# A change to a kernel

A Trainium2 kernel in raw Bass. Each change is traced through the code before it is run; then its result is given, and at the end why.

## The inputs

From the reference program:

~~~python
D_MODEL = 1024
BATCH = 1
SEQ = 512
DEPTH = 2
DEC_BATCH = 1
DEC_SEQ = 64
PAST_LEN = 1024
CHUNK = 64
MIX = D_MODEL
A_HEADS = 8
A_KV_HEADS = 2
A_HEAD_DIM = (MIX // 2) // A_HEADS
WINDOW = 128
WINDOW_CHUNKS = WINDOW // CHUNK
ROPE_THETA = 500000.0
ROPE_DIM = A_HEAD_DIM // 4
M_HEADS = 4
M_HEAD_DIM = (MIX // 2) // M_HEADS
D_FF = 4 * D_MODEL
NORM_EPS = 1e-6
NEG = -1e30
A_Q = A_HEADS * A_HEAD_DIM
A_KV = A_KV_HEADS * A_HEAD_DIM
M_W = M_HEADS * M_HEAD_DIM
IN_COLS = A_Q + 2 * A_KV + 4 * M_W + 2 * M_HEADS
kernel_name = 'hymba_mlstm_swa_sink_streaming_step'
_drawn_inputs = setup_inputs
def setup_inputs(seed: int = 0) -> dict:
    key = jax.random.key(seed)
    ks = jax.random.split(key, 20)
    f32 = jnp.float32
    nrm = lambda k, s: jax.random.normal(k, s, dtype=f32)
    gate_b = jnp.concatenate([
        0.1 * nrm(ks[9], (DEPTH, M_HEADS)),
        jnp.linspace(3.0, 6.0, M_HEADS, dtype=f32)[None, :] + 0.1 * nrm(ks[10], (DEPTH, M_HEADS))], axis=-1)
    return {
        'x_prompt': nrm(ks[0], (BATCH, SEQ, D_MODEL)),
        'x_sample': nrm(ks[1], (DEC_BATCH, DEC_SEQ, D_MODEL)),
        'cache_k': nrm(ks[2], (DEPTH, DEC_BATCH, WINDOW, A_KV_HEADS, A_HEAD_DIM)),
        'cache_v': nrm(ks[3], (DEPTH, DEC_BATCH, WINDOW, A_KV_HEADS, A_HEAD_DIM)),
        'state_C': 0.1 * nrm(ks[4], (DEPTH, DEC_BATCH, M_HEADS, M_HEAD_DIM, M_HEAD_DIM)),
        'state_n': 0.1 * nrm(ks[5], (DEPTH, DEC_BATCH, M_HEADS, M_HEAD_DIM)),
        'state_m': 0.5 * nrm(ks[6], (DEPTH, DEC_BATCH, M_HEADS)),
        'norm1_g': 1.0 + 0.02 * nrm(ks[7], (DEPTH, D_MODEL)),
        'w_in': nrm(ks[8], (DEPTH, D_MODEL, IN_COLS)) * D_MODEL ** -0.5,
        'gate_b': gate_b,
        'attn_sink': 0.5 * nrm(ks[11], (DEPTH, A_HEADS)),
        'mnorm_g': 1.0 + 0.02 * nrm(ks[12], (DEPTH, M_W)),
        'w_out': nrm(ks[13], (DEPTH, MIX, D_MODEL)) * MIX ** -0.5,
        'norm2_g': 1.0 + 0.02 * nrm(ks[14], (DEPTH, D_MODEL)),
        'w_up': nrm(ks[15], (DEPTH, D_MODEL, D_FF)) * D_MODEL ** -0.5,
        'w_down': nrm(ks[16], (DEPTH, D_FF, D_MODEL)) * D_FF ** -0.5,
        'final_g': 1.0 + 0.02 * nrm(ks[17], (D_MODEL,)),
    }
def setup_inputs(seed=0):
    import zlib
    import numpy as np
    out = dict(_drawn_inputs(seed))
    spreads = {}
    factors = {'attn_sink': 8.0, 'mnorm_g': 5.29, 'final_g': 8.245, 'norm2_g': 2.972}
    for name, (base, spread) in spreads.items():
        noise = np.random.default_rng([zlib.crc32(name.encode()), seed]).standard_normal(out[name].shape)
        drawn = base * np.exp(spread * noise) if base else spread * noise
        out[name] = __import__('jax').numpy.asarray(drawn.astype(out[name].dtype))
    for name, factor in factors.items():
        out[name] = (out[name] * factor).astype(out[name].dtype)
    return out
~~~

## The kernel

This version passes the check below. Parts that the changes do not touch are left out, as marked.

~~~python
from contextlib import ExitStack
import concourse.bass as bass
from concourse import mybir
F32 = mybir.dt.float32
F32R = mybir.dt.float32r
ALU = mybir.AluOpType
ACT = mybir.ActivationFunctionType
AX = mybir.AxisListType
P = 128
DM = 1024
KT = DM // P
SEQ, DEC = 512, 64
T = SEQ + DEC
HALF = T // 2
DEPTH = 2
L = 64
# ... lines 17 to 19 left out
WIN = 128
AH, AG, AD = 8, 2, 64
# ... lines 22 to 29 left out
FF = 4 * DM
GROUPS = FF // DM
EPS = 1e-6
A_SCALE = float(AD) ** -0.5
K_SCALE = float(MD) ** -0.5
ROPE_DIM = AD // 4
# ... lines 36 to 42 left out
S_MLP = 31
SLOTS = S_MLP + GROUPS * KT
TILES = SLOTS + 8
# ... lines 46 to 51 left out
def constants():
# ... lines 53 to 56 left out
    half = ROPE_DIM // 2
# ... lines 58 to 82 left out
def hymba_step(nc, inputs, outs):
    (x_prompt, x_sample, cache_k, cache_v, state_C, state_n, state_m, norm1_g, w_in, gate_b,
     attn_sink, mnorm_g, w_out, norm2_g, w_up, w_down, final_g, const) = inputs
    (y_prompt, y_sample, p_k, p_v, p_C, p_n, p_m, s_k, s_v, s_C, s_n, s_m) = outs
    with ExitStack() as ctx:
        def sem(name):
            return ctx.enter_context(nc.semaphore(name))
# ... lines 90 to 101 left out
        xg = place("xg", [P, KT, T], where=top[0])
# ... lines 103 to 105 left out
        hid_h = place("hid_h", [P, KT, T], F32R)
        hl_off = top[0]
        hid_l = place("hid_l", [P, KT, T], F32R)
# ... lines 109 to 121 left out
        rms = place("rms", [P, T])
        ssum = place("ssum", [P, T])
        tmp_off = top[0]
        tmp = [place(f"tmp{i}", [P, T]) for i in range(3)]
        sqr = tmp[2]
        stage = place("stage", [P, 2, KT * 2 * P])
        w_hi = place("w_hi", [P, 2, KT * P], F32R)
        w_lo = place("w_lo", [P, 2, KT * P], F32R)
# ... lines 130 to 132 left out
        ident, ones = io[:, 0:P], io[:, P:2 * P]
# ... lines 134 to 137 left out
        last_sq = place("last_sq", [P, T], where=xl_off)
# ... lines 139 to 172 left out
        eps_col = small[:, 0:1]
        sink_c = [small[:, 8 + AJ * l:8 + AJ * (l + 1)] for l in range(DEPTH)]
        nsink_c = [small[:, 16 + AJ * l:16 + AJ * (l + 1)] for l in range(DEPTH)]
        bi_c = [small[0:MH, 24 + l:25 + l] for l in range(DEPTH)]
        ms_c = [small[0:MH, 26 + l:27 + l] for l in range(DEPTH)]
        bf_c = [small[32:32 + MH, 24 + l:25 + l] for l in range(DEPTH)]
        att_s = small[:, 32:64]
        def gain(n, k):
            r = 2 * DEPTH if n == 2 * DEPTH else n // 2 + (DEPTH if n % 2 else 0)
            return gains[:, r * KT + k:r * KT + k + 1]
        psum = ctx.enter_context(nc.psum_tensor("psum", [P, 8, 512], F32))
        acc = [psum[:, 2 * i:2 * i + 2, 0:HALF] for i in range(2)]
# ... lines 185 to 191 left out
        s_hi, s_lo = sem("s_hi"), sem("s_lo")
        s_gz = sem("s_gz")
        s_tile = sem("s_tile")
        s_evac = sem("s_evac")
# ... lines 196 to 201 left out
        s_r0 = sem("s_r0")
        s_sum, s_ss, s_rms = sem("s_sum"), sem("s_ss"), sem("s_rms")
# ... lines 204 to 221 left out
        s_dn = sem("s_dn")
        s_tv, s_vev, s_tk, s_kev, s_wv = sem("s_tv"), sem("s_vev"), sem("s_tk"), sem("s_kev"), sem("s_wv")
        s_e, s_ex, s_swp, s_sw, s_nd = sem("s_e"), sem("s_ex"), sem("s_swp"), sem("s_sw"), sem("s_nd")
        s_bc, s_qw, s_nq, s_nm = sem("s_bc"), sem("s_qw"), sem("s_nq"), sem("s_nm")
        s_dsq, s_hsq, s_em, s_mx = sem("s_dsq"), sem("s_hsq"), sem("s_em"), sem("s_mx")
        s_nu, s_nn, s_u, s_st = sem("s_nu"), sem("s_nn"), sem("s_u"), sem("s_st")
        s_ssm, s_s2, s_rs, s_hm, s_hmh, s_hmd = (sem("s_ssm"), sem("s_s2"), sem("s_rs"), sem("s_hm"), sem("s_hmh"),
# ... lines 229 to 234 stand in the diff
            return s if s < S_WOA else (S_WOA + 2 * (s - S_WOA) if s < S_MLP else s + 8)
        def end_tile(g):
            return TILES * (g // SLOTS) + tile_of(g % SLOTS + 1)
        landed, got = {}, [0, 0]
        for n in range(PAIRS * DEPTH):
            got[n % 2] += 16 * {2: 4, 3: 4, 12: 2, 13: 2}.get(n % PAIRS, 1)
            landed[n] = got[n % 2]
        fills = {}
        def plan_fills(kind, first, end, steps, counts, at_last):
            u = first
            for c in range(steps):
                for i, n in enumerate(at_last if c == steps - 1 else counts):
# ... lines 247 to 271 left out
        def x_ready(n, k):
# ... lines 273 to 275 left out
            return s_evac, TILES * l + (S_WOA + 8 if second else TILES - 8) + k + 1
# ... lines 277 to 284 left out
        def pair_cols(p):
            return slice(p * P, p * P + rows(p))
# ... lines 287 to 301 left out
        def _(sp):
            sp.dma_start(io[:], const[:, C_ID:C_ID + 2 * P]).then_inc(s_const, 16)
            zf = z[:, :, :].rearrange("p a t -> p (a t)")
            sp.dma_start(zf[0:DEC, 4 * DM:5 * DM], x_sample[0]).then_inc(s_xsin, 16)
            xp = zf[:, 0:4 * DM].rearrange("p (t c) -> p t c", t=4)
            def load_x(q):
                rows2, cols = slice(q % 2 * 2, q % 2 * 2 + 2), slice(q // 2 * 512, (q // 2 + 1) * 512)
                sp.dma_start(xp[:, rows2, cols], x_prompt[0, q % 2 * 2 * P:(q % 2 + 1) * 2 * P, cols].rearrange(
# ... lines 310 to 312 left out
            sp.wait_ge(s_xsin, 16)
            for l in range(DEPTH):
                for p in range(S_MLP // 2 + 1):
                    n = PAIRS * l + p
                    if p >= 2:
                        sp.wait_ge(s_lo, SLOTS * l + 2 * (p - 2) + 1)
                    elif l:
                        sp.wait_ge(s_lo, SLOTS * l - 2 + 2 * p)
                    dst = stage[:, n % 2, :]
                    if p == 0:
                        sp.dma_start(dst[:, 0:KT * P].rearrange("p (k c) -> p k c", k=KT),
# ... lines 324 to 327 left out
                    elif p in (2, 3):
                        d5 = dst.rearrange("p (k q g c) -> p k q g c", k=KT, q=2, g=AG)
                        for q in range(2):
                            for g in range(AG):
                                col = g * AJ * AD + (2 * (p - 2) + q) * AD
                                sp.dma_start(d5[:, :, q, g, :], w_in[l, :, col:col + AD].rearrange(
                                    "(k p) c -> p k c", p=P)).then_inc(s_ld[n % 2], 16)
                    elif p < 12:
                        col = COL_K if p == 1 else (COL_MK, COL_MQ, COL_MO, COL_MV)[(p - 4) // 2] + (p % 2) * 2 * P
                        sp.dma_start(dst.rearrange("p (k c) -> p k c", k=KT),
                                     w_in[l, :, col:col + 2 * P].rearrange("(k p) c -> p k c", p=P)).then_inc(s_ld[n % 2], 16)
                        if n == 1:
                            sp.dma_start(rstage[:], const[:, C_R:C_R + R_COLS]).then_inc(s_rc, 16)
                    else:
                        cols = slice((p % 2) * 4 * P, (p % 2 + 1) * 4 * P)
                        d3 = dst.rearrange("p (k c) -> p k c", k=AJ)
                        if p < 14:
                            for g in range(AG):
                                sp.dma_start(d3[g * AD:(g + 1) * AD], w_out[l, g * AJ * AD:(g + 1) * AJ * AD, cols].rearrange(
                                    "(j p) c -> p j c", p=AD)).then_inc(s_ld[n % 2], 16)
                        else:
                            sp.dma_start(d3, w_out[l, AQ:, cols].rearrange("(k p) c -> p k c", p=P)).then_inc(s_ld[n % 2], 16)
                slot_m = SLOTS * l + S_MLP
                with sp.Fori(0, GROUPS) as g:
                    for pi in range(4):
                        if pi < 2:
                            sp.wait_ge(s_lo, slot_m - 2 + 8 * g + 2 * pi)
                        else:
                            sp.wait_ge(s_uw, 4 * (UP * l + 4 * g + pi - 2) + 4)
                        sp.dma_start(raw_of(pi), w_up[l, :, bass.ds(g * DM + pi * 2 * P, 2 * P)].rearrange(
                            "(k p) c -> p k c", p=P)).then_inc(s_ld[pi % 2], 16)
                    for d in range(4):
                        if d < 2:
                            sp.wait_ge(s_uw, 4 * (UP * l + 4 * g + d + 2) + 4)
                        else:
# ... lines 363 to 372 stand in the diff
            chain = [0]
            def link(ins):
                chain[0] += 1
                ins.then_inc(s_pool, 1)
                pool.wait_ge(s_pool, chain[0])
            def squares(n):
                if n:
                    pool.wait_ge(s_ss, n)
                tiles = (KT if n < 2 * DEPTH else KT - 1) if n else 3
                for k in range(tiles):
                    pool.wait_ge(*x_ready(n, k))
                    if k == 0:
                        link(nc.gpsimd.tensor_tensor(ssum[:], x[:, k, :], x[:, k, :], ALU.mult))
                    else:
                        link(nc.gpsimd.tensor_tensor(sqr[:], x[:, k, :], x[:, k, :], ALU.mult))
                        last = nc.gpsimd.tensor_tensor(ssum[:], ssum[:], sqr[:], ALU.add)
                        if k < tiles - 1:
                            link(last)
                last.then_inc(s_sum, 1)
            squares(0)
            for l in range(DEPTH):
                for p in range(NP):
# ... lines 395 to 400 left out
                    nc.gpsimd.tensor_tensor(wsv[0:r, :, 0:MD], vtok[0:r], w.to_broadcast([r, MH, MD]), ALU.mult).then_inc(s_wv, 1)
                    if p:
                        pool.wait_ge(s_nq, (NP - 1) * l + p)
                        nc.gpsimd.tensor_tensor(nq[0:r, :, 0:r], nq[0:r, :, 0:r], sw[0:r, :, 0:r], ALU.add).then_inc(s_dn, 1)
                squares(2 * l + 2)
        @block.scalar
        def _(act):
            chain = [0]
            def link(ins):
                chain[0] += 1
                ins.then_inc(s_act, 1)
                act.wait_ge(s_act, chain[0])
            A = nc.scalar.activation
            zf = z[:, :, :].rearrange("p a t -> p (a t)")
            def split(g):
                if g >= SLOTS * DEPTH:
                    return
                l, s = g // SLOTS, g % SLOTS
                n = PAIRS * l + (s + 1) // 2
                act.wait_ge(s_ld[n % 2], landed[n])
                if g >= 2:
                    act.wait_ge(s_tile, end_tile(g - 2))
                if s == 0:
                    act.wait_ge(s_gz, 2)
                    A(w_hi[:, g % 2, :].rearrange("p (k a b) -> p k a b", k=KT, b=32)[:, :, 0:2, 0:MH],
                      gate_raw(n), ACT.Copy).then_inc(s_hi, 1)
                    return
                k = KT if s < S_WOA or s >= S_MLP else 4
                A(w_hi[:, g % 2, :].rearrange("p (k c) -> p k c", k=k),
                  stage[:, n % 2, :].rearrange("p (k q c) -> p k q c", k=k, q=2)[:, :, (s + 1) % 2, :],
                  ACT.Copy).then_inc(s_hi, 1)
            def norm_tile(n, k):
                act.wait_ge(*x_ready(n, k))
                A(xh[:, k, :], x[:, k, :], ACT.Copy, scale=gain(n, k)).then_inc(s_xh, 1)
            def whole_tile(n, k):
                A(xn[k // 4][:, k % 4, :], x[:, k, :], ACT.Copy, scale=gain(n, k)).then_inc(s_xn, 1)
            def round_sums(l, n, b, lo=0, hi=4):
                act.wait_ge(s_tf, 7 * l + n)
                if b == 1:
                    A(th[:, b, lo:hi, :], t2f[:, lo:hi, :], ACT.Copy, scale=-1.0).then_inc(s_th, 1)
                else:
                    A(th[:, b, lo:hi, :], tf[:, b, lo:hi, :], ACT.Copy).then_inc(s_th, 1)
            def rms_of(n):
                act.wait_ge(s_ss, n + 1)
# ... lines 445 to 447 left out
                A(two(tmp[0][:]), psum[:, 4:6, 0:HALF], ACT.Identity, bias=eps_col, scale=1.0 / DM).then_inc(s_r0, 1)
# ... lines 449 to 457 left out
            with nc.allow_non_contiguous_dma(reason="a few bytes"):
                act.dma_start(small[0:MH, 24:24 + DEPTH], gate_b[:, 0:MH].rearrange("l h -> h l")).then_inc(s_sml, 16)
                act.dma_start(small[32:32 + MH, 24:24 + DEPTH], gate_b[:, MH:].rearrange("l h -> h l")).then_inc(s_sml, 16)
                act.dma_start(small[0:MH, 26:26 + DEPTH], state_m.rearrange("l b h -> (b h) l")).then_inc(s_sml, 16)
            def copy_x(k):
                act.wait_ge(s_xT, 2 + k)
                A(x[:, k, 0:SEQ], psum[:, k, :], ACT.Copy).then_inc(s_x0a, 1)
# ... lines 465 to 476 left out
            for k in range(3, KT):
                A(z[:, 2 + k - 3, :], x[:, k, :], ACT.Square).then_inc(s_sqa, 1)
            act.wait_ge(s_rc, 16)
            A(rconst[:], rstage[:], ACT.Copy).then_inc(s_rcon, 1)
            for l in range(DEPTH):
# ... lines 482 to 501 left out
                A(row(3, 1), row(2, 1), ACT.Ln, bias=1.0).then_inc(s_g1, 1)
# ... lines 503 to 509 left out
                A(vwin[:, 4:8, :], psum[:, 6, :].rearrange("p (n c) -> p n c", n=4), ACT.Copy).then_inc(s_seta, 1)
# ... lines 511 to 513 left out
                act.dma_start(s_k[l, 0].rearrange("t g d -> t (g d)"), kout[0:DEC, 1, :]).then_inc(s_kvo, 16)
                act.dma_start(p_v[l, 0].rearrange("t g d -> t (g d)"), vwin[:, SAMPLE - 2, :]).then_inc(s_kvo, 16)
                act.dma_start(s_v[l, 0].rearrange("t g d -> t (g d)"), vwin[0:DEC, SAMPLE, :]).then_inc(s_kvo, 16)
                def fill(kind, c, i):
                    for s in slots_done(kind, c, i):
                        split(g0 + s + 2)
                        if S_MO <= s < S_MV:
                            act.wait_ge(s_evac, TILES * l + s + 1)
                            A(z[:, 12 + s - S_MO, :], z[:, 12 + s - S_MO, :], ACT.Exp, scale=-1.0).then_inc(s_moe, 1)
                fill("s", 0, 0)
                for c in range(NC):
# ... lines 525 to 528 left out
                    for j in range(AJ):
                        A(prob[:, j, 0:nk], psum[:, 4 + j // 2, (j % 2) * (WIN + L):(j % 2) * (WIN + L) + nk], ACT.Exp,
                          bias=att_s[:, 4 + j:5 + j], scale=A_SCALE, accum_out=att_s[:, 8 + j:9 + j])
                    act.wait_ge(s_sn, a + 1)
                    A(att_s[:, 16:16 + AJ], att_s[:, 12:12 + AJ], ACT.Exp).then_inc(s_p, 1)
# ... lines 534 to 555 left out
                def scores_exp(p):
                    r = rows(p)
                    act.wait_ge(s_e, NP * l + p + 1)
                    A(eexp[0:r, :, 0:r], ch(5, p)[0:r], ACT.Exp).then_inc(s_ex, 1)
                def token_major(p, dst, arrived, done):
                    r = rows(p)
                    act.wait_ge(arrived, NP * l + p + 1)
                    A(dst[0:r], psum[0:r, 7, :].rearrange("p (h d) -> p h d", h=MH), ACT.Copy).then_inc(done, 1)
                def finish(p):
                    act.wait_ge(s_hm, NP * l + p + 1)
                    A(hid_h[:, MH:2 * MH, pair_cols(p)], tt(tmp[2], p), ACT.Copy).then_inc(s_hmh, 1)
# ... lines 567 to 573 left out
                for p in range(NP):
# ... lines 575 to 580 left out
                    A(hsq[:, :, 0:r], ch(6, p), ACT.Square).then_inc(s_hsq, 1)
                    act.wait_ge(s_nd, a + 1)
                    A(dsq[:, :, 0:r], ch(4, p), ACT.Square, scale=EPS ** 0.5).then_inc(s_dsq, 1)
# ... lines 584 to 591 left out
                    A(tt(tmp[1], p), rstd[:, :, 0:r], ACT.Square, scale=0.5 ** 0.5).then_inc(s_rs, 1)
# ... lines 593 to 604 left out
                def up_hi_raw(g, pi):
                    act.wait_ge(*up_loaded(l, g, pi))
                    A(w_tile(w_hi, slot_m), raw_of(pi)[:, :, 0:P], ACT.Copy).then_inc(s_uh, 1)
                def up_hi_s21(u, n=3):
                    act.wait_ge(s_su, 4 * u + n)
                    A(w_tile(w_hi, slot_m + 1), s21[:].rearrange("p a k c -> p (a k) c"), ACT.Copy).then_inc(s_uh, 1)
                def up_hi_s34(u):
                    act.wait_ge(s_su, 4 * u + 4)
                    A(xh[:, 0:4, HALF:HALF + 2 * P], s34[:], ACT.Copy).then_inc(s_uh, 1)
                def up_hi_a22(pi):
                    A(w6_h[:], raw_of(pi)[:, 4:8, P:2 * P], ACT.Copy).then_inc(s_uh, 1)
                def down_hi(g, i):
                    act.wait_ge(*down_loaded(l, g, i))
                    A(w_tile(w_hi, slot_m + i), tile_raw(i), ACT.Copy).then_inc(s_hi, 1)
                def even_tile(u, pi):
# ... lines 620 to 622 left out
                    A(mix[:, 0, :], mix[:, 0, :], ACT.Square).then_inc(s_ev, 1)
                    act.wait_ge(s_ev, 2 * u + 2)
                    A(hid_h[:, 2 * pi, :], mix[:, 0, :], ACT.Copy).then_inc(s_hidh, 1)
                def odd_tile(u, pi):
                    act.wait_ge(s_c22, u + 2)
                    act.wait_ge(s_pr, 7 * u + 7)
                    A(mix[:, 1, 0:HALF], psum[:, 6 + pi % 2, 0:HALF], ACT.Relu, scale=-1.0).then_inc(s_fa, 1)
                    A(mix[:, 1, HALF:T], mix[:, 1, HALF:T], ACT.Relu, scale=-1.0).then_inc(s_od, 1)
                    act.wait_ge(s_fa, u + 3)
                    act.wait_ge(s_od, 2 * u + 1)
                    A(mix[:, 1, :], mix[:, 1, :], ACT.Square).then_inc(s_od, 1)
                    act.wait_ge(s_od, 2 * u + 2)
                    A(hid_h[:, 2 * pi + 1, :], mix[:, 1, :], ACT.Copy).then_inc(s_hidh, 1)
                def plain_hi(i):
                    act.wait_ge(*up_loaded(l, 0, 0))
                    A(w_tile(w_hi, slot_m + i), tile_raw(i), ACT.Copy).then_inc(s_uh, 2)
                def plain_relu(i, free):
                    A(two(mix[:, i, :]), acc[(tile_m + i) % 2], ACT.Relu).then_inc(free, 1)
                def plain_rest(i, free, step):
                    u = UP * l
                    act.wait_ge(free, u + 3)
                    A(mix[:, i, :], mix[:, i, :], ACT.Square).then_inc(step, 2)
                    act.wait_ge(step, 2 * u + 2)
                    A(hid_h[:, i, :], mix[:, i, :], ACT.Copy).then_inc(s_hidh, 1)
                def first_pair():
# ... lines 648 to 660 left out
                    A(small[:, 5:6], eps_col, ACT.Copy).then_inc(s_snap, 4)
                    act.wait_ge(s_pr, 7 * u + 7)
                    up_hi_s21(u + 1, 4)
                def squares(k):
                    if k >= 3:
                        act.wait_ge(s_sa, 6 * l + k - 2)
                    A((ssum, rms, sqr)[0 if k == 0 else 1 + k % 2][:], x[:, k, :], ACT.Square).then_inc(s_sq, 1)
                def group(g, first=False, last=False):
                    if first:
                        first_pair()
                    for pi in range(int(first), 4):
                        u = UP * l + 4 * g + pi
                        bank_a = psum[:, 6 + pi % 2, 0:HALF]
                        act.wait_ge(s_pr, 7 * u + 1)
                        act.wait_ge(s_fd, u + 2)
                        A(snap[:, 0, :], bank_a, ACT.Copy).then_inc(s_snap, 1)
# ... lines 677 to 689 left out
                        A(snap[:, 1, :], bank_a, ACT.Copy).then_inc(s_snap, 1)
                        act.wait_ge(s_pr, 7 * u + 4)
                        act.wait_ge(s_c22, u + 1)
                        A(snap[:, 2, :], psum[:, bank_c + pi % 2, 0:HALF], ACT.Copy).then_inc(s_snap, 1)
# ... lines 694 to 699 left out
                        if first:
                            for k in range(*((3, 3), (3, 5), (5, KT))[pi - 1]):
                                squares(k)
                        act.wait_ge(s_pr, 7 * u + 5)
                        A(snap[:, 3, :], bank_a, ACT.Copy).then_inc(s_snap, 1)
                        if first or pi < 3:
                            act.wait_ge(s_pr, 7 * u + 6)
                        if first and pi < 3:
                            up_hi_s21(u + 1, 4)
                        elif pi < 3:
                            up_hi_s34(u + 1)
                        elif first:
                            down_hi(g, 1)
                        even_tile(u, pi)
                    odd_tile(UP * l + 4 * g + 3, 3)
# ... lines 715 to 721 stand in the diff
                        elif last:
                            split(g0 + SLOTS + i - 6)
                        elif i == 6:
                            up_hi_raw(g + 1, 0)
                        else:
                            up_hi_s21(UP * l + 4 * g + 4)
                            up_hi_s34(UP * l + 4 * g + 4)
                        if last and l < DEPTH - 1:
                            norm_tile(2 * l + 2, i)
                        elif last:
                            act.wait_ge(*x_ready(2 * DEPTH, i))
                            A(xg[:, i, :], x[:, i, :], ACT.Copy, scale=gain(2 * DEPTH, i)).then_inc(s_xg, 1)
# ... lines 734 to 741 left out
                act.wait_ge(s_tile, end_tile(slot_m - 2))
# ... lines 743 to 750 left out
                act.wait_ge(s_tile, end_tile(slot_m - 1))
                plain_hi(1)
                norm_tile(n, 7)
                whole_tile(n, 7)
                round_sums(l, 5, 1, 2, 4)
                group(0, first=True)
                with act.Fori(1, GROUPS - 1) as g:
# ... lines 758 to 778 stand in the diff
        def _(dve):
            chain = [0]
            def link(ins):
                chain[0] += 1
                ins.then_inc(s_dve, 1)
                dve.wait_ge(s_dve, chain[0])
            V = nc.vector
            f = lambda ap: ap.bitcast(F32)
            def split(g):
                if g >= SLOTS * DEPTH:
                    return
                l, s = g // SLOTS, g % SLOTS
# ... lines 791 to 795 left out
                else:
                    k = KT if s < S_WOA or s >= S_MLP else 4
                    pick = lambda w: w[:, g % 2, :].rearrange("p (k c) -> p k c", k=k)
                    src = stage[:, n % 2, :].rearrange("p (k q c) -> p k q c", k=k, q=2)[:, :, (s + 1) % 2, :]
                V.tensor_tensor(pick(w_lo), src, f(pick(w_hi)), ALU.subtract).then_inc(s_lo, 1)
            def norm_tile(n, k):
                dve.wait_ge(s_xh, KT * n + k + 1)
                V.scalar_tensor_tensor(xl[:, k, :], x[:, k, :], gain(n, k), f(xh[:, k, :]),
                                       ALU.mult, ALU.subtract).then_inc(s_xl, 1)
            def rms_of(n):
                dve.wait_ge(s_r0, n + 1)
                link(V.scalar_tensor_tensor(tmp[1][:], tmp[1][:], -1.0, tmp[0][:], ALU.mult, ALU.mult))
                last = V.scalar_tensor_tensor(rms[:], tmp[1][:], 1.5, rms[:], ALU.add, ALU.mult)
                if n % 2:
                    link(last)
                    last = V.tensor_tensor(rms[:], rms[:], rms[:], ALU.mult)
                last.then_inc(s_rms, 1)
                dve.wait_ge(s_rms, n + 1)
            V.memset(eps_col, EPS).then_inc(s_gain, 1)
# ... lines 815 to 818 left out
            V.memset(f(w_hi[:, 0, :]), 0.0).then_inc(s_gz, 1)
            V.memset(f(w_lo[:, 0, :]), 0.0).then_inc(s_gz, 1)
# ... lines 821 to 823 left out
            V.tensor_copy(x[:, :, SEQ:T], psum[:, 7, :].rearrange("p (k t) -> p k t", k=KT)).then_inc(s_xs, 1)
            def copy_x(k):
                dve.wait_ge(s_xT, 2 + k)
                V.tensor_copy(x[:, k, 0:SEQ], psum[:, k, :]).then_inc(s_x0, 1)
# ... lines 828 to 853 left out
            def rotary(l, s, out):
                t = TILES * l + tile_of(s)
                src = acc[t % 2]
                dve.wait_ge(s_tile, t + 1)
# ... lines 858 to 864 left out
                V.tensor_tensor(two(tmp[1][:]), src, two(z[:, 0, :]), ALU.mult).then_inc(s_evac, 1)
                link(V.tensor_tensor(tmp[0][:], tmp[0][:], z[:, 1, :], ALU.mult))
                dve.wait_ge(s_evac, t + 1)
                V.tensor_tensor(out, tmp[0][:], tmp[1][:], ALU.add).then_inc(s_rot, 1)
            for l in range(DEPTH):
                g0, t0 = SLOTS * l, TILES * l
                def plain(s, out, scale=None):
                    t = t0 + tile_of(s)
                    dve.wait_ge(s_tile, t + 1)
                    if scale is None:
                        return V.tensor_tensor(two(out), acc[t % 2], two(rms[:]), ALU.mult).then_inc(s_evac, 1)
                    return V.scalar_tensor_tensor(two(out), acc[t % 2], scale, two(rms[:]), ALU.mult, ALU.mult).then_inc(s_evac, 1)
                def add_x(t, m):
                    dve.wait_ge(s_tile, t + 1)
                    V.tensor_tensor(two(x[:, m, :]), two(x[:, m, :]), acc[t % 2], ALU.add).then_inc(s_evac, 1)
                split(g0 + 2)
                rms_of(2 * l)
                dve.wait_ge(s_tile, t0 + 1)
                a0 = acc[t0 % 2]
                V.tensor_tensor(two(row(0)), a0[0:MH], two(rms[0:MH, :]), ALU.mult)
                V.tensor_tensor(two(row(1, 1)), a0[32:32 + MH], two(rms[32:32 + MH, :]), ALU.mult).then_inc(s_evac, 1)
# ... lines 886 to 1060 left out
                for p in range(NP):
# ... lines 1062 to 1075 left out
                    V.scalar_tensor_tensor(m2, ch(6, p), 1.0 / MD, dsq[:, :, 0:r], ALU.mult, ALU.add).then_inc(s_s2, 1)
# ... lines 1077 to 1082 left out
                    V.tensor_tensor(hm, z[:, 4:8, pair_cols(p)], rs, ALU.mult).then_inc(s_hm, 1)
# ... lines 1084 to 1097 left out
                def up_lo_s21(u, n=2):
                    dve.wait_ge(s_uh, 4 * u + n)
                    V.tensor_tensor(w_tile(w_lo, slot_m + 1), s21[:].rearrange("p a k c -> p (a k) c"),
                                    f(w_tile(w_hi, slot_m + 1)), ALU.subtract).then_inc(s_uw, 1)
# ... lines 1102 to 1108 left out
                def up_sums(g, pi, v, swapped=False):
# ... lines 1110 to 1117 left out
                    V.tensor_tensor(s1, a21, a22, ALU.add).then_inc(s_su, 1)
                    V.tensor_tensor(s3, a11, a21, ALU.add).then_inc(s_su, 1)
                    dve.wait_ge(s_su, 4 * u + 1)
                    V.tensor_tensor(s2, s1, a11, ALU.add).then_inc(s_su, 1)
                    dve.wait_ge(s_su, 4 * u + 3)
                    V.tensor_tensor(s4, s2, a12, ALU.add).then_inc(s_su, 1)
                def down_lo(g, i):
                    dve.wait_ge(s_hi, slot_m + 8 * g + i + 1)
                    V.tensor_tensor(w_tile(w_lo, slot_m + i), tile_raw(i), f(w_tile(w_hi, slot_m + i)),
                                    ALU.subtract).then_inc(s_lo, 1)
                def hid_low(g, k):
                    dve.wait_ge(s_hidh, hid0 + 8 * g + k + 1)
                    V.tensor_tensor(hid_l[:, k, :], mix[:, k % 2, :], f(hid_h[:, k, :]), ALU.subtract).then_inc(s_hid, 1)
                def add_square(k):
# ... lines 1132 to 1134 left out
                    V.tensor_tensor(ssum[:], ssum[:], (rms, sqr)[k % 2][:], ALU.add).then_inc(s_sum if k == KT - 1 else s_sa, 1)
                def sum_rounded(b, n, lo=0, hi=4):
                    dve.wait_ge(s_th, 5 * l + n)
                    if b == 1:
                        V.scalar_tensor_tensor(tl[:, b, lo:hi, :], t2f[:, lo:hi, :], -1.0, f(th[:, b, lo:hi, :]),
                                               ALU.mult, ALU.subtract).then_inc(s_tl, 1)
                    else:
                        V.tensor_tensor(tl[:, b, lo:hi, :], tf[:, b, lo:hi, :], f(th[:, b, lo:hi, :]), ALU.subtract).then_inc(s_tl, 1)
# ... lines 1143 to 1146 left out
                def first_pair():
# ... lines 1148 to 1151 left out
                    V.tensor_tensor(tf[:, 2], xn[1][:, :, HALF:T], xn[0][:, :, HALF:T], ALU.subtract).then_inc(s_tf, 1)
                    V.tensor_tensor(tf[:, 3], t2f, xn[1][:, :, 0:HALF], ALU.subtract).then_inc(s_tf, 1)
# ... lines 1154 to 1164 left out
                def group(g, first=False, last=False):
                    if first:
                        first_pair()
                    for pi in range(int(first), 4):
# ... lines 1169 to 1181 left out
                        else:
                            dve.wait_ge(s_evac, tile_m + 8 * g)
                        V.tensor_tensor(mix[:, 0, 0:HALF], psum[:, bank_d + pi % 2, 0:HALF], snap[:, 0, :], ALU.add).then_inc(s_fd, 1)
# ... lines 1185 to 1202 left out
                        V.tensor_tensor(mix[:, 1, HALF:T], snap[:, 3, :], snap[:, 2, :], ALU.add).then_inc(s_c22, 1)
                        dve.wait_ge(s_pr, 7 * u + 6)
                        V.tensor_tensor(mix[:, 0, HALF:T], psum[:, bank_c + pi % 2, 0:HALF], snap[:, 1, :], ALU.add).then_inc(s_fc, 1)
                        if first and pi < 3:
                            up_lo_s21(u + 1, 3)
                            add_square(2 * pi - 1)
                            add_square(2 * pi)
                        elif pi < 3:
                            up_lo_s34(u + 1)
                        elif first:
                            down_lo(g, 1)
                    hid_low(g, 6)
# ... lines 1215 to 1221 stand in the diff
                            dve.wait_ge(s_evac, t)
                        else:
                            dve.wait_ge(s_hid, hid0 + 8 * g + 8)
                        V.tensor_tensor(two(tmp[0][:]), acc[(tile_m + i) % 2], two(rms[:]), ALU.mult).then_inc(s_dm, 1)
                        dve.wait_ge(s_dm, 8 * GROUPS * l + 8 * g + i + 1)
                        V.tensor_tensor(x[:, i, :], x[:, i, :], tmp[0][:], ALU.add).then_inc(s_evac, 1)
                        if i < 6:
                            down_lo(g, i + 2)
                        elif last:
                            split(g0 + SLOTS + i - 6)
# ... lines 1232 to 1236 left out
                        if i == 5 and not last:
                            up_sums(g + 1, 0, None)
                        if last and l < DEPTH - 1:
# ... lines 1240 to 1242 left out
                def second_sum(k):
                    V.scalar_tensor_tensor(t2f[:, k, :], x[:, 4 + k, HALF:T], gain(n, 4 + k), tf[:, 0, k, :],
                                           ALU.mult, ALU.add).then_inc(s_tf, 1)
# ... lines 1246 to 1257 left out
                V.tensor_tensor(tf[:, 0], xn[0][:, :, 0:HALF], xn[0][:, :, HALF:T], ALU.subtract).then_inc(s_tf, 1)
# ... lines 1259 to 1261 left out
                dve.wait_ge(s_evac, t0 + tile_of(S_WOM) + 6)
# ... lines 1263 to 1268 left out
                dve.wait_ge(s_evac, t0 + tile_of(S_WOM) + 7)
                second_sum(2)
                sum_rounded(1, 2, 0, 2)
                norm_tile(n, 6)
                add_wom(7)
                dve.wait_ge(s_evac, t0 + tile_of(S_WOM) + 8)
                second_sum(3)
                norm_tile(n, 7)
                group(0, first=True)
# ... lines 1278 to 1295 stand in the diff
            TR = nc.tensor.transpose
            zf = z[:, :, :].rearrange("p a t -> p (a t)")
            def products(t, lhs, k, first, last, hi_mov, lo_mov):
                ins = None
                for n, (w, mov) in enumerate(((w_hi, hi_mov), (w_hi, lo_mov), (w_lo, hi_mov))):
                    for a in range(2):
                        ins = M(acc[t % 2][:, a, :], lhs(w), mov[:, k, a * HALF:(a + 1) * HALF],
                                start=first and n == 0, stop=last and n == 2)
                return ins
            def sum_squares(n):
                pe.wait_ge(s_sum, n + 1)
# ... lines 1307 to 1310 left out
                parts = [ssum[:]] if n else [ssum[:], z[:, 2, :]]
                for a in range(2):
                    for i, part in enumerate(parts):
                        ins = M(psum[:, 4 + a, 0:HALF], ones, part[:, a * HALF:(a + 1) * HALF], start=i == 0,
                                stop=i == len(parts) - 1)
                ins.then_inc(s_ss, 1)
            def unit(l, u):
                s, e = u // 8, u % 8
                g = SLOTS * l + s
                if e == 0:
                    pe.wait_ge(s_lo, g + 1)
                    if s == S_WOA:
                        pe.wait_ge(s_ao, NC * (l + 1))
                if s < S_WOA:
                    t, k, first, last = TILES * l + s, e, e == 0, e == 7
# ... lines 1326 to 1328 left out
                    mov = (xh, xl)
                    kk = k
                else:
                    m, k = e // 4, e % 4
                    t, first, last = TILES * l + tile_of(s) + m, k == 0, k == 3
                    lhs = lambda w: w[:, g % 2, k * 2 * P + m * P:k * 2 * P + (m + 1) * P]
                    mov = (hid_h, hid_l)
                    kk = k + (4 if s >= S_WOM else 0)
                if first and t >= 2:
                    pe.wait_ge(s_evac, t - 1)
                ins = products(t, lhs, kk, first, last, *mov)
                if last:
                    ins.then_inc(s_tile, 1)
            def wom_first(l):
                g, t = SLOTS * l + S_WOM, TILES * l + tile_of(S_WOM)
                pe.wait_ge(s_lo, g + 1)
                pe.wait_ge(s_evac, t - 1)
                for a in range(2):
                    pe.wait_ge(s_hmd, NP * (l + 1) if a else NP * l + -(-HALF // P))
# ... lines 1348 to 1352 left out
                ins.then_inc(s_tile, 1)
# ... lines 1354 to 1361 left out
            def turn_x(half):
                for t in range(4):
                    if t % 2 == 0:
                        pe.wait_ge(s_xin[2 * half + t // 2], 16)
# ... lines 1366 to 1374 left out
            TR(psum[:, 6, 0:56], zf[0:56, 5 * DM:5 * DM + P], ident[0:56, 0:56]).then_inc(s_gnT, 1)
            pe.wait_ge(s_x0, 1)
            pe.wait_ge(s_x0a, 1)
            for l in range(DEPTH):
# ... lines 1379 to 1392 left out
                pe.wait_ge(s_evac, TILES * l + S_AV + 1)
                pe.wait_ge(s_cl, 16 * 3 * (l + 1))
                pe.wait_ge(s_rms, 2 * l + 1)
# ... lines 1396 to 1407 left out
                for c in range(NC):
                    a, nk = NC * l + c, keys(c)
                    for j in range(AJ):
                        for g in range(AG):
                            d, at = slice(g * AD, (g + 1) * AD), (j // 2) * (WIN + L)
# ... lines 1413 to 1450 left out
                    if c == 4:
# ... lines 1452 to 1455 left out
                        M(psum[:, 7, 64:64 + NP * MH], ones[0:MH, :], g9[0:MH, 48:48 + NP * MH], start=True, stop=True).then_inc(s_gt, 1)
# ... lines 1457 to 1480 left out
                pe.wait_ge(s_evac, TILES * l + S_MO)
# ... lines 1482 to 1487 left out
                pe.wait_ge(s_evac, TILES * l + S_WOA)
# ... lines 1489 to 1491 left out
                for p in range(NP):
# ... lines 1493 to 1508 left out
                    M(psum[:, 4, 0:MD + 1], ktok[0:r, MH - 1], wsv[0:r, MH - 1], start=True, stop=True).then_inc(s_nu, 1)
# ... lines 1510 to 1533 left out
                    M(psum[:, 6, 0:MH * r].rearrange("p (h t) -> p h t", h=MH), ones, hsq[:, :, 0:r], start=True, stop=True).then_inc(s_ssm, 1)
# ... lines 1535 to 1551 left out
                def up_pair(g, pi, first=False, swapped=False):
# ... lines 1553 to 1575 left out
                    if pi < 2:
                        pe.wait_ge(s_evac, tile_m + 8 * g - 1)
# ... lines 1578 to 1584 left out
                    if pi < 2:
                        pe.wait_ge(s_evac, tile_m + 8 * g)
# ... lines 1587 to 1601 left out
                def down_tile(g, i):
                    pe.wait_ge(s_lo, slot_m + 8 * g + i + 1)
                    if i >= 2:
                        pe.wait_ge(s_evac, tile_m + 8 * g + i - 1)
                    elif i:
                        pe.wait_ge(s_fc, UP * l + 4 * g + 6)
                    else:
                        pe.wait_ge(s_fd, UP * l + 4 * g + 6)
                    for k in range(KT):
                        if i == 0:
                            pe.wait_ge(s_hid, hid0 + 8 * g + k + 1)
                        lhs = lambda w: w[:, (slot_m + i) % 2, k * P:(k + 1) * P]
                        ins = products(tile_m + i, lhs, k, k == 0, k == KT - 1, hid_h, hid_l)
                    ins.then_inc(s_tile, 1)
                def plain_pair():
                    u = UP * l
                    for i in range(2):
                        pe.wait_ge(s_uw, 4 * u + 2 * i + 2)
                        pe.wait_ge(s_evac, tile_m - 1 + i)
# ... lines 1621 to 1623 left out
                            lhs = lambda w: w[:, (slot_m + i) % 2, k * P:(k + 1) * P]
                            ins = products(tile_m + i, lhs, k, k == 0, k == KT - 1, xh, xl)
                            if i == 1 and k == 3:
                                ins.then_inc(s_pr, 1)
                        ins.then_inc(s_pr, 3)
                plain_pair()
                for pi in range(1, 4):
                    up_pair(0, pi, pi == 1, True)
# ... lines 1632 to 1676 stand in the diff
        "attn_sink", "mnorm_g", "w_out", "norm2_g", "w_up", "w_down", "final_g"]
_OUTS = [(1, SEQ, DM), (1, DEC, DM)] + [(DEPTH, 1, WIN, AG, AD)] * 2 + [
    (DEPTH, 1, MH, MD, MD), (DEPTH, 1, MH, MD), (DEPTH, 1, MH)] + [(DEPTH, 1, DEC, AG, AD)] * 2 + [
    (DEPTH, 1, MH, MD, MD), (DEPTH, 1, MH, MD), (DEPTH, 1, MH)]
def kernel(**inputs):
    import numpy as _np
    import concourse.bacc as _bacc
    from concourse.bass_utils import run_bass_kernel_spmd as _run
# ... lines 1685 to 1687 left out
    ins = [nc.dram_tensor(name, a.shape, F32, kind="ExternalInput").ap() for name, a in arrays.items()]
    outs = [nc.dram_tensor(f"out_{i}", shape, F32, kind="ExternalOutput").ap() for i, shape in enumerate(_OUTS)]
# ... lines 1690 to 1692 left out
~~~

## The check

Each version is built for the chip and then run in the instruction-level simulator with its race detector on. The run must end, and the outputs must be finite and agree with the reference within bounds. A version can fail by a data race, a semaphore race, a deadlock, NaN or inf, wrong values, a read of memory that it has not written, or a refusal by the build. The simulator fills memory that was never written with NaN and refuses most reads of bytes that still belong to an earlier tile.

## Change 1, to the kernel above

~~~diff
--- before.py
+++ after.py
@@ -229,6 +229,7 @@
                                                  sem("s_hmd"))
         s_ct, s_co = sem("s_ct"), sem("s_co")
         s_lsq = sem("s_lsq")
+        s_lhalf, s_lx, s_xgh = sem("s_lhalf"), sem("s_lx"), sem("s_xgh")
         s_xg, s_yt, s_yed, s_yea = sem("s_xg"), sem("s_yt"), sem("s_yed"), sem("s_yea")
         s_kvo, s_mo, s_cno, s_yo = sem("s_kvo"), sem("s_mo"), sem("s_cno"), sem("s_yo")
         def tile_of(s):
@@ -363,10 +364,13 @@
                             sp.wait_ge(s_lo, slot_m + 8 * g + 2 * (d - 2) + 2)
                         sp.dma_start(raw_of(d), w_down[l, bass.ds(g * DM, DM), bass.ds(d * 2 * P, 2 * P)].rearrange(
                             "(k p) c -> p k c", p=P)).then_inc(s_ld[d % 2], 16)
-            for t in range(4):
+            for t in range(3):
                 sp.wait_ge(s_yed, t + 1)
                 sp.wait_ge(s_yea, t + 1)
                 sp.dma_start(y_prompt[0, t * P:(t + 1) * P, :], zf[:, t * DM:(t + 1) * DM]).then_inc(s_yo, 16)
+            sp.wait_ge(s_yed, 4)
+            sp.wait_ge(s_yea, 4)
+            sp.dma_start(y_sample[0], zf[0:DEC, 4 * DM:5 * DM]).then_inc(s_yo, 16)
             sp.wait_ge(s_yo, 5 * 16)
         @block.gpsimd
         def _(pool):
@@ -715,7 +719,7 @@
                     if first:
                         act.wait_ge(s_hid, 8 * GROUPS * l + 8)
                         rms_of(2 * l + 1)
-                    for i in range(KT):
+                    for i in range(KT - 1 if last and l == DEPTH - 1 else KT):
                         act.wait_ge(s_tile, tile_m + 8 * g + i + 1)
                         if i < 6:
                             down_hi(g, i + 2)
@@ -758,21 +762,39 @@
                     group(g)
                 group(GROUPS - 1, last=True)
                 act.wait_ge(s_uw, 4 * UP * (l + 1))
-            act.wait_ge(s_ss, 2 * DEPTH + 1)
-            sums = psum[:, 1, 0:5]
-            link(A(att_s[:, 0:5], sums, ACT.Ln, bias=eps_col, scale=1.0 / DM))
-            link(A(att_s[:, 0:5], att_s[:, 0:5], ACT.Exp, scale=-0.5))
-            A(att_s[:, 5:10], att_s[:, 0:5], ACT.Square, scale=0.5 ** 0.5)
-            A(att_s[:, 10:15], sums, ACT.Identity, bias=eps_col, scale=1.0 / DM).then_inc(s_r0, 1)
+            def last_gained(half):
+                cols = slice(half * HALF, (half + 1) * HALF)
+                A(xg[:, KT - 1, cols], x[:, KT - 1, cols], ACT.Copy, scale=gain(2 * DEPTH, KT - 1)).then_inc(s_xgh, 1)
+            def last_factor(half):
+                lo, hi = ((0, 2), (2, 5))[half]
+                part = lambda at: att_s[:, at + lo:at + hi]
+                act.wait_ge(s_ss, 2 * DEPTH + 1 + half)
+                sums = psum[:, 1, lo:hi]
+                link(A(part(0), sums, ACT.Ln, bias=eps_col, scale=1.0 / DM))
+                link(A(part(0), part(0), ACT.Exp, scale=-0.5))
+                A(part(5), part(0), ACT.Square, scale=0.5 ** 0.5)
+                A(part(10), sums, ACT.Identity, bias=eps_col, scale=1.0 / DM).then_inc(s_r0, 1)
+            def last_columns(t, n, bank):
+                m = P if t < 4 else DEC
+                act.wait_ge(s_yt, n)
+                A(zf[0:m, t * DM + 512:(t + 1) * DM], psum[0:m, bank, :], ACT.Copy,
+                  scale=att_s[0:m, t:t + 1]).then_inc(s_yea, 1)
+            act.wait_ge(s_lx, 1)
+            last_gained(0)
+            last_factor(0)
+            act.wait_ge(s_evac, TILES * DEPTH)
+            last_gained(1)
             act.wait_ge(s_rms, 2 * DEPTH + 1)
-            for t in range(5):
-                m = P if t < 4 else DEC
-                act.wait_ge(s_yt, (5, 6, 7, 8, 10)[t])
-                A(zf[0:m, t * DM + 512:(t + 1) * DM], psum[0:m, (0, 2, 3, 1, 0)[t], :], ACT.Copy,
-                  scale=att_s[0:m, t:t + 1]).then_inc(s_yea, 1)
+            last_columns(0, 3, 0)
+            last_factor(1)
+            last_columns(1, 4, 2)
+            act.wait_ge(s_rms, 2 * DEPTH + 2)
+            last_columns(2, 6, 3)
+            last_columns(4, 8, 0)
+            last_columns(3, 10, 1)
             act.wait_ge(s_yed, 5)
             act.wait_ge(s_yea, 5)
-            act.dma_start(y_sample[0], zf[0:DEC, 4 * DM:5 * DM]).then_inc(s_yo, 16)
+            act.dma_start(y_prompt[0, 3 * P:4 * P, :], zf[:, 3 * DM:4 * DM]).then_inc(s_yo, 16)
             act.wait_ge(s_cno, 16 * 4 * DEPTH)
             act.wait_ge(s_kvo, 16 * 6 * DEPTH)
         @block.vector
@@ -1215,7 +1237,7 @@
                     hid_low(g, 7)
                     if first:
                         rms_of(2 * l + 1)
-                    for i in range(KT):
+                    for i in range(KT - 1 if last and l == DEPTH - 1 else KT):
                         t = tile_m + 8 * g + i
                         dve.wait_ge(s_tile, t + 1)
                         if i:
@@ -1278,18 +1300,40 @@
                 with dve.Fori(1, GROUPS - 1) as g:
                     group(g)
                 group(GROUPS - 1, last=True)
-            dve.wait_ge(s_evac, TILES * DEPTH)
-            V.tensor_tensor(last_sq[:], x[:, KT - 1, :], x[:, KT - 1, :], ALU.mult).then_inc(s_lsq, 1)
-            dve.wait_ge(s_r0, 2 * DEPTH + 1)
-            link(V.scalar_tensor_tensor(att_s[:, 5:10], att_s[:, 5:10], -1.0, att_s[:, 10:15], ALU.mult, ALU.mult))
-            V.scalar_tensor_tensor(att_s[:, 0:5], att_s[:, 5:10], 1.5, att_s[:, 0:5], ALU.add, ALU.mult).then_inc(s_rms, 1)
-            dve.wait_ge(s_rms, 2 * DEPTH + 1)
+            def last_half(half):
+                cols = slice(half * HALF, (half + 1) * HALF)
+                last_x = x[:, KT - 1, cols]
+                if half:
+                    dve.wait_ge(s_tile, TILES * DEPTH)
+                else:
+                    dve.wait_ge(s_lhalf, 1)
+                    dve.wait_ge(s_evac, TILES * DEPTH - 1)
+                link(V.tensor_tensor(tmp[0][:, cols], psum[:, 2 + half, 0:HALF], rms[:, cols], ALU.mult))
+                V.tensor_tensor(last_x, last_x, tmp[0][:, cols], ALU.add).then_inc((s_lx, s_evac)[half], 1)
+                dve.wait_ge(*((s_lx, 1), (s_evac, TILES * DEPTH))[half])
+                V.tensor_tensor(last_sq[:, cols], last_x, last_x, ALU.mult).then_inc(s_lsq, 1)
+            def last_factor(half):
+                lo, hi = ((0, 2), (2, 5))[half]
+                part = lambda at: att_s[:, at + lo:at + hi]
+                dve.wait_ge(s_r0, 2 * DEPTH + 1 + half)
+                link(V.scalar_tensor_tensor(part(5), part(5), -1.0, part(10), ALU.mult, ALU.mult))
+                V.scalar_tensor_tensor(part(0), part(5), 1.5, part(0), ALU.add, ALU.mult).then_inc(s_rms, 1)
+                dve.wait_ge(s_rms, 2 * DEPTH + 1 + half)
             zf = z[:, :, :].rearrange("p a t -> p (a t)")
-            for t in range(5):
+            def last_columns(t, n, bank):
                 m = P if t < 4 else DEC
-                dve.wait_ge(s_yt, (1, 2, 3, 4, 9)[t])
-                V.tensor_scalar(zf[0:m, t * DM:t * DM + 512], psum[0:m, 4 + t % 4, :], att_s[0:m, t:t + 1], None,
+                dve.wait_ge(s_yt, n)
+                V.tensor_scalar(zf[0:m, t * DM:t * DM + 512], psum[0:m, bank, :], att_s[0:m, t:t + 1], None,
                                 ALU.mult).then_inc(s_yed, 1)
+            last_half(0)
+            last_half(1)
+            last_factor(0)
+            last_columns(0, 1, 4)
+            last_columns(1, 2, 5)
+            last_factor(1)
+            last_columns(2, 5, 6)
+            last_columns(4, 7, 4)
+            last_columns(3, 9, 7)
         @block.tensor
         def _(pe):
             M = nc.tensor.matmul
@@ -1632,45 +1676,70 @@
                 sum_squares(2 * l + 1)
                 for i in range(KT):
                     down_tile(0, i)
-                with pe.Fori(1, GROUPS) as g:
+                with pe.Fori(1, GROUPS if l < DEPTH - 1 else GROUPS - 1) as g:
                     for pi in range(4):
                         up_pair(g, pi)
                     for i in range(KT):
                         down_tile(g, i)
+                if l == DEPTH - 1:
+                    for pi in range(4):
+                        up_pair(GROUPS - 1, pi)
+                    for i in range(KT - 1):
+                        down_tile(GROUPS - 1, i)
             def turn(t, half, bank):
                 m = P if t < 4 else DEC
                 for k in range(4):
                     ins = TR(psum[0:m, bank, k * P:(k + 1) * P], xg[:, half * 4 + k, t * P:t * P + m], ident)
                 ins.then_inc(s_yt, 1)
-            def add_sums(squares, first):
-                for t in range(4):
-                    M(psum[:, 1, t:t + 1], squares[:, t * P:(t + 1) * P], ones[:, 0:1], start=first and t == 0, stop=not first,
-                      skip_group_check=True)
+            def column_sum(squares, t, first, last):
+                if t < 4:
+                    return M(psum[:, 1, t:t + 1], squares[:, t * P:(t + 1) * P], ones[:, 0:1], start=first, stop=last,
+                             skip_group_check=True)
                 for q in range(2):
-                    ins = M(psum[q * DEC:(q + 1) * DEC, 1, 4:5], squares[:, SEQ:T], ones[:, 0:1], start=False, stop=not first,
+                    ins = M(psum[q * DEC:(q + 1) * DEC, 1, 4:5], squares[:, SEQ:T], ones[:, 0:1], start=False, stop=last,
                             skip_group_check=True)
                 return ins
-            pe.wait_ge(s_sum, 2 * DEPTH + 1)
-            pe.wait_ge(s_evac, TILES * DEPTH - 1)
-            add_sums(ssum, True)
-            pe.wait_ge(s_xg, 4)
+            def last_tile():
+                t = TILES * DEPTH - 1
+                pe.wait_ge(s_lo, SLOTS * (DEPTH - 1) + S_MLP + 8 * GROUPS)
+                pe.wait_ge(s_evac, t - 1)
+                for a in range(2):
+                    cols = slice(a * HALF, (a + 1) * HALF)
+                    for k in range(KT):
+                        if a == 1 and k == 6:
+                            pe.wait_ge(s_sum, 2 * DEPTH + 1)
+                            pe.wait_ge(s_evac, t)
+                            for c in range(5):
+                                column_sum(ssum, c, c == 0, False)
+                            pe.wait_ge(s_lsq, 1)
+                            for c in range(2):
+                                ins = column_sum(last_sq, c, False, True)
+                            ins.then_inc(s_ss, 1)
+                        for n, (w, mov) in enumerate(((w_hi, hid_h), (w_hi, hid_l), (w_lo, hid_h))):
+                            ins = M(acc[1][:, a, :], w[:, (SLOTS * (DEPTH - 1) + S_MLP + 7) % 2, k * P:(k + 1) * P], mov[:, k, cols],
+                                    start=k == 0 and n == 0, stop=k == KT - 1 and n == 2)
+                    ins.then_inc((s_lhalf, s_tile)[a], 1)
+            last_tile()
+            pe.wait_ge(s_xg, KT - 1)
             turn(0, 0, 4)
             turn(1, 0, 5)
-            pe.wait_ge(s_lsq, 1)
-            add_sums(last_sq, False).then_inc(s_ss, 1)
-            turn(2, 0, 6)
-            turn(3, 0, 7)
-            pe.wait_ge(s_xg, KT)
-            pe.wait_ge(s_evac, TILES * DEPTH)
+            pe.wait_ge(s_xgh, 1)
             turn(0, 1, 0)
             turn(1, 1, 2)
+            pe.wait_ge(s_lsq, 2)
+            for c in range(2, 5):
+                ins = column_sum(last_sq, c, False, True)
+            ins.then_inc(s_ss, 1)
+            turn(2, 0, 6)
+            pe.wait_ge(s_xgh, 2)
             turn(2, 1, 3)
-            pe.wait_ge(s_r0, 2 * DEPTH + 1)
-            turn(3, 1, 1)
             pe.wait_ge(s_yed, 1)
             turn(4, 0, 4)
             pe.wait_ge(s_yea, 1)
             turn(4, 1, 0)
+            turn(3, 0, 7)
+            pe.wait_ge(s_r0, 2 * DEPTH + 2)
+            turn(3, 1, 1)
 def norm_rows(g):
     return g.rearrange("l (k p) -> (l k) p", p=P)
 _INS = ["x_prompt", "x_sample", "cache_k", "cache_v", "state_C", "state_n", "state_m", "norm1_g", "w_in", "gate_b",
~~~

### Trace

1. The hunks in order.
   - Semaphores: adds `s_lhalf`, `s_lx`, `s_xgh`.
   - SP tail: rows 0 to 2 of `y_prompt` and then `y_sample` are stored here; prompt block 3 moves to ACT.
   - ACT and DVE `group`: tile 7 of the last group of the last layer is skipped.
   - ACT tail: gains, factors and output columns split in two; touches `xg`, `att_s`, `zf`, PSUM banks 0 to 3.
   - DVE tail: `last_half`, split factor, new column order; touches `tmp[0]`, `x`, `last_sq`, `att_s`, banks 2 to 7.
   - PE: last group peeled, `last_tile` by column halves, column sums in bank 1, turns reordered.

2. Constants: T = 576, HALF = 288, SLOTS = 31 + 32 = 63, TILES = 71, so TILES*DEPTH = 142. The last tile is 141, and 141 % 2 = 1, so `acc[1]` is banks 2 and 3. DVE reads `psum[:, 2 + half, 0:HALF]`, which matches. The slot is 63 + 31 + 31 = 125, which is odd; `(63 + 31 + 7) % 2` is 1. The `s_lo` target is 126, equal to `slot_m + 8*3 + 7 + 1`. The wait `s_evac >= 140` equals the old `tile_m + 8 * g + i - 1`. These close.

3. Is an increment lost by the shorter loops? PE gives `s_lhalf` for a = 0 and `s_tile` for a = 1, so `s_tile` still ends at 142. DVE gives `s_evac` 142 in `last_half(1)`. `s_dm` stops one short, and no printed later wait needs it. ACT's skipped trip would have called `split(126)`, which returns at once, and written `xg[7]`, now written by `last_gained`. `s_xg` ends at 7 and PE waits for `KT - 1` = 7. Peeled `up_pair` and `down_tile` take a Python integer, as the g = 0 calls do. Closed.

4. Does splitting the tile by columns break its accumulation? For a = 0 the 24 matmuls go to bank 2, the first with `start`; for a = 1 they go to bank 3. At a = 1, k = 6 the sums go to bank 1, whose `start` on c = 0 clears only bank 1 (the Trainium skill's PSUM page confines the clear to one bank and the written quadrants). Bank 3 keeps its bits. Columns 1 to 4 find clear bits and overwrite; the `last_sq` products then add. The wait `s_evac >= 141` shows that tile 140 has left banks 0 and 1. Closed.

5. Are the operands of `last_half` ready? Half 0 waits for `s_lhalf` 1 and `s_evac` 141; the latter covers the i = 6 reader of `tmp[0]`. The product is linked before the add, and the add is waited on through `s_lx` 1 or `s_evac` 142 before the square. Half 1 uses other columns. `last_sq` columns 0 to 287 exist at `s_lsq` 1, and PE reads columns 0 to 255. The five `ssum` columns are covered by `s_sum` 5: pool gives three increments, DVE's `add_square` two. Each DVE instruction reads at most one PSUM tensor. Closed.

6. Do the tails wait in a circle? The turns give `s_yt`: (0,0) 1, (1,0) 2, (0,1) 3, (1,1) 4, (2,0) 5, (2,1) 6, (4,0) 7, (4,1) 8, (3,0) 9, (3,1) 10. DVE's 1, 2, 5, 7, 9 with banks 4, 5, 6, 4, 7 match; ACT's 3, 4, 6, 8, 10 with banks 0, 2, 3, 0, 1 match. ACT passes `s_ss` 5, then `s_evac` 142, `s_rms` 5, `s_yt` 3, then `s_ss` 6. PE reaches `s_ss` 6 after `s_xgh` 1 and `s_lsq` 2, neither of which needs `last_factor(1)`. DVE waits for `s_r0` 5, then 6. No cycle.

7. Are reused output banks free? Turn (1,1) writes bank 2 after `s_xgh` 1, which follows `s_lx` 1 and so the linked read of bank 2. Turn (2,1) writes bank 3 after `s_xgh` 2, which follows `s_evac` 142. Turn (4,0) waits for `s_yed` 1 and turn (4,1) for `s_yea` 1. Turn (3,1) takes bank 1 after `s_r0` 6. Turn (1,1) reads `xg[7]` columns 128 to 255, inside half 0; turn (2,1) needs columns up to 383 and waits for both halves. These close.

8. Bank 1 has one more pair. After `s_ss` reaches 5, ACT runs `sums = psum[:, 1, lo:hi]` with columns 0 to 1, first in the Ln, and last in `A(part(10), sums, ACT.Identity, ...).then_inc(s_r0, 1)`. Meanwhile PE does turns and then `pe.wait_ge(s_lsq, 2)` and `column_sum(last_sq, c, False, True)` for c = 2 to 4, writing columns 2 to 4 of bank 1 on all four quadrants. Does anything hold those writes behind ACT's reads?

9. Following every edge into the writes: `s_lsq` 2 comes from `last_half(1)`, which waits for `s_tile` 142 and its own steps, before DVE's `last_factor(0)` waits for `s_r0` 5. `s_xgh` 1 is incremented by `last_gained(0)`, before ACT's `last_factor(0)`. `s_xg` 7 is earlier still. PE's first `s_r0` wait is for 6, after the writes. No edge runs from the Ln or Identity read to columns 2 to 4. The bytes differ, but the bank and quadrants are the same. The Trainium skill's PSUM page says that a TensorE write and a ScalarE read of one bank and quadrant collide even at disjoint columns, and asks for a guard by bank.

10. Is the overlap likely in time? After `s_ss` 5 PE still has six matmuls of the tile, DVE three dependent operations, and PE sixteen transposes in four turns. ACT has four tiny activations, perhaps with table loads. ACT probably finishes first, so a check by actual overlap might stay quiet; a check by ordering would not.

11. Remaining: `att_s` ranges 0:2, 5:7, 10:12 and 2:5, 7:10, 12:15 are disjoint between halves. `s_yed` 4 and `s_yea` 4 correspond to t = 4, whose store SP issues; the fifth is t = 3, stored by ACT after both reach 5. `s_yo` totals 5 × 16 across SP and ACT. Where `xg` and `last_sq` lie over other buffers is in lines left out, but their earlier PE readers precede the signals on PE's in-order matmuls.

12. Arithmetic, counts and banks close except for bank 1. There PE's second batch of column sums is unordered with ACT's first read of the sums, a possible bank conflict that does not certainly overlap in time. No other fault was found, so the forecast is a bank conflict reported as a data race, with real room for a pass if only overlapping bytes or actual simultaneity count.

Verdict before the run: it fails with a data race (chance of passing: 45 in 100).

### Result

The version failed with a data race.

~~~text
PsumBankConflict: PSUM bank conflict (core 0): PE WRITE(psum) and the earlier Activation READ(psum) both use PSUM bank 1, partitions 0-31, and nothing orders them: the earlier instruction is Activation instruction #993 and engine PE is only synchronized with Activation instructions through #989.
Prior Instruction I-2734 : ACT Activation out=[dt.float32@small_85_set+42:[[64, 128], [1, 2]]] in=[dt.float32@psum_set+512:[[4096, 128], [1, 2]], dt.float32@small_85_set:[[64, 128], [1, 1]], 0.0009765625, 0] func=ActivationFunctionType.Identity  update:S[s_r0]++1
Current Instruction I-14219 :  PE Matmult wait:S[s_lsq]>=2 out=[dt.float32@psum_set+514:[[4096, 128], [1, 1]]] in=[dt.float32@io_74_set+128:[[256, 128], [1, 1]], dt.float32@last_sq_79_set+256:[[576, 128], [1, 128]]] start_tensor_calc=False stop_tensor_calc=True tile_size=(128, 128) tile_position=(0, 0) 
~~~

## Trying a fix

Steps 8 and 9 found this fault. Activation #993 is the `s_r0` Identity read of bank 1, and I-14219 is the c = 2 column sum. PE is synchronized only through #989. The second batch needs a wait for `s_r0` 5.

~~~diff
--- before.py
+++ after.py
@@ -1728,4 +1728,5 @@
             turn(1, 1, 2)
             pe.wait_ge(s_lsq, 2)
+            pe.wait_ge(s_r0, 2 * DEPTH + 1)
             for c in range(2, 5):
                 ins = column_sum(last_sq, c, False, True)
~~~

The Identity read increments `s_r0` to 5 and follows the linked Ln read, so both reads of bank 1 precede the second batch. ACT reaches that increment from `s_lx` 1 and `s_ss` 5, neither of which needs the new wait, so no circle forms. The increment to 6 follows `s_ss` 6 and thus this wait. No other printed bank pair looks open; what remains is a hidden overlay of buffers in left-out lines. Chance of passing: 88 in 100.

The patched version passed the check.

The run confirms that the ordering edge removes the bank conflict and that the added wait makes no deadlock; the patched version was not run on a chip. The patch cures the fault. It gives up the overlap of ACT's first read with the second batch of sums and the turn right behind them, `turn(2, 0, 6)`, while the four turns ahead stay free. The other later write to bank 1, `turn(3, 1, 1)`, already waits for `s_r0` 6.

## Why change 1 failed

The rule that decides the case is that a TensorE write and a ScalarE read must not meet in one PSUM bank and quadrant, even at disjoint columns. It comes from the Trainium skill's PSUM page. The checker's report names bank 1 and partitions 0-31, one quadrant, and says that nothing orders the two accesses.

Before the change, all the tail's sums preceded the single `s_ss` increment that released ACT, and the later write to bank 1, `turn(3, 1, 1)`, waited for `s_r0` 5.

The trace in hindsight. Steps 8 and 9 decided the case and hold.

Step 3 is false in "would have called `split(126)`": for l = 1, i = 7 the argument is 63 + 63 + 7 - 6 = 127. It still returns at once, since 127 >= 126. Step 1 is loose in "rows 0 to 2": SP stores blocks 0 to 2 of `y_prompt`, each of P = 128 rows.

The doubt in step 10 is settled: the checker judged by ordering, not by overlap in time. Step 12's doubt about disjoint bytes is settled too: sharing the bank and the quadrant was enough.

Step 11 rested partly on lines left out: the calls that place `xg` and `last_sq` are printed, but which buffers they overlap is not. The patched version passed with both placements as they were, so the check found no second fault there.

To carry over. When a reduction kept in one PSUM bank is split so that another engine reads the first columns early, check that every later TensorE write to that bank in a quadrant that was read is ordered after that read, even if the columns differ.
